# A change to a kernel

A Trainium2 kernel in raw Bass. Each change is traced through the code before it is run; then its result is given, and at the end why.

## The inputs

From the reference program:

~~~python
D_MODEL = 1024
BATCH = 1
SEQ = 2048
DEPTH = 1
D_MIX = D_MODEL
D_POOL = D_MIX // 2
POOL_WINDOWS = (2, 4, 8, 16)
N_POOL_GROUPS = len(POOL_WINDOWS)
POOL_GROUP = D_POOL // N_POOL_GROUPS
D_CONV = D_MIX - D_POOL
CONV_WIDTH = 3
D_PROJ = D_POOL + 3 * D_CONV
N_EXPERTS = 16
N_EXPERT_GROUPS = 4
EXPERTS_PER_GROUP = N_EXPERTS // N_EXPERT_GROUPS
TOP_K = 2
D_EXPERT = D_MODEL // 2
EXPERT_BLOCK = 128
ALPHA = float((2 * DEPTH) ** 0.25)
BETA = float((8 * DEPTH) ** -0.25)
LN_EPS = 1e-5
kernel_name = "hybrid_pool_conv_grouped_moe_deepnorm"
_drawn_inputs = setup_inputs
def setup_inputs(seed: int = 0) -> dict:
    key = jax.random.key(seed)
    ks = jax.random.split(key, 20)
    f32 = jnp.float32
    nrm = lambda k, shape: jax.random.normal(k, shape, f32)
    return {
        "x": nrm(ks[0], (BATCH, SEQ, D_MODEL)),
        "ln_in_g": 1.0 + 0.02 * nrm(ks[1], (D_MODEL,)),
        "ln_in_b": 0.02 * nrm(ks[2], (D_MODEL,)),
        "w_in": nrm(ks[3], (DEPTH, D_MODEL, D_PROJ)) * D_MODEL ** -0.5,
        "pool_w": nrm(ks[4], (DEPTH, N_POOL_GROUPS, POOL_GROUP, POOL_GROUP)) * POOL_GROUP ** -0.5,
        "pool_scale": 1.0 + 0.1 * nrm(ks[5], (DEPTH, D_POOL)),
        "conv_w": nrm(ks[6], (DEPTH, CONV_WIDTH, D_CONV)) * CONV_WIDTH ** -0.5,
        "conv_b": 0.02 * nrm(ks[7], (DEPTH, D_CONV)),
        "w_out": nrm(ks[8], (DEPTH, D_MIX, D_MODEL)) * (D_MIX ** -0.5 * BETA),
        "ln1_g": 1.0 + 0.02 * nrm(ks[9], (DEPTH, D_MODEL)),
        "ln1_b": 0.02 * nrm(ks[10], (DEPTH, D_MODEL)),
        "w_router": nrm(ks[11], (D_MODEL, N_EXPERTS)) * D_MODEL ** -0.5,
        "router_bias": 0.01 * nrm(ks[12], (N_EXPERTS,)),
        "exp_w1": nrm(ks[13], (DEPTH, N_EXPERTS, D_MODEL, D_EXPERT)) * D_MODEL ** -0.5,
        "exp_w3": nrm(ks[14], (DEPTH, N_EXPERTS, D_MODEL, D_EXPERT)) * D_MODEL ** -0.5,
        "exp_w2": nrm(ks[15], (DEPTH, N_EXPERTS, D_EXPERT, D_MODEL)) * (D_EXPERT ** -0.5 * BETA),
        "ln2_g": 1.0 + 0.02 * nrm(ks[16], (DEPTH, D_MODEL)),
        "ln2_b": 0.02 * nrm(ks[17], (DEPTH, D_MODEL)),
    }
def setup_inputs(seed=0):
    import zlib
    import numpy as np
    out = dict(_drawn_inputs(seed))
    spreads = {}
    factors = {}
    for name, (base, spread) in spreads.items():
        noise = np.random.default_rng([zlib.crc32(name.encode()), seed]).standard_normal(out[name].shape)
        drawn = base * np.exp(spread * noise) if base else spread * noise
        out[name] = __import__('jax').numpy.asarray(drawn.astype(out[name].dtype))
    for name, factor in factors.items():
        out[name] = (out[name] * factor).astype(out[name].dtype)
    return out
~~~

## The kernel

This version passes the check below. Parts that the changes do not touch are left out, as marked.

~~~python
from contextlib import ExitStack
import numpy as np
import concourse.bass as bass
import concourse.mybir as mybir
F32 = mybir.dt.float32
F32R = mybir.dt.float32r
F16 = mybir.dt.float16
I32 = mybir.dt.int32
U32 = mybir.dt.uint32
ACT = mybir.ActivationFunctionType
ALU = mybir.AluOpType
AX = mybir.AxisListType
P = 128
SEQ = 2048
D = 1024
KT = D // P
CHUNK = 512
NCH = SEQ // CHUNK
# ... lines 19 to 21 left out
NG = len(WINDOWS)
# ... lines 23 to 28 left out
FT = DE // P
ALPHA = float(2.0 ** 0.25)
EPS = 1e-5
UNIT = 2048
RING = 8
RING1 = 4
CU = 12
# ... lines 36 to 40 left out
COLS = NE * CAP
NONE = float(SEQ)
ROW = D + NE
# ... lines 44 to 47 left out
class Chain:
    def __init__(self, eng, sem):
        self.eng, self.sem, self.n = eng, sem, 0
    def mark(self, ins):
        ins.then_inc(self.sem, 1)
# ... lines 53 to 56 left out
    def link(self, ins):
        self.need(self.mark(ins))
def carry(eng, sem):
    eng.sem_inc(sem, 1)
def build(nc, x, ln_in_g, ln_in_b, w_in, pool_w, pool_scale, conv_w, conv_b, w_out, ln1_g, ln1_b,
          w_router, router_bias, exp_w1, exp_w3, exp_w2, ln2_g, ln2_b, out):
    h0_dram = nc.dram_tensor("h0_scratch", (SEQ, D), F32).ap()
    def h0_tile(tile):
        return h0_dram[tile * P:(tile + 1) * P, :]
    def h0_rows(tile):
# ... lines 67 to 72 stand in the diff
    w1_v = exp_w1[0].rearrange("(g i) (k p) f -> i g p k f", p=P, g=NEG)
    w3_v = exp_w3[0].rearrange("(g i) (k p) f -> i g p k f", p=P, g=NEG)
    w2_v = exp_w2[0].rearrange("(g i) (k p) n -> i g p k n", p=P, g=NEG)
    with ExitStack() as ctx:
        def sb(name, shape, dt=F32):
            return ctx.enter_context(nc.sbuf_tensor(name, shape, dt))
        def sem(name):
            return ctx.enter_context(nc.semaphore(name))
# ... lines 81 to 84 left out
        ring_hi = sb("ring_hi", [P, RING, UNIT], F32R)
        ring_hi_end = nc.sbuf_base
        ring_at = ring_hi_end - 4 * RING * UNIT
        ring_lo = sb("ring_lo", [P, RING, UNIT], F32R)
        ring_lo_end = nc.sbuf_base
        stage = sb("stage", [P, 2, UNIT])
        ident = sb("ident", [P, P])
# ... lines 92 to 113 left out
        LOW = ARENA - (EU - 2) * UNIT
# ... lines 115 to 132 left out
        assert m.at <= arena_at + 4 * (LOW + UNIT)
        g_in = m("g_in", [P, D])
# ... lines 135 to 142 stand in the diff
        sum_b = m("sum_b", [P, HIST + CHUNK])
        sum_b_at = m.at - 4 * (HIST + CHUNK)
# ... lines 145 to 151 left out
        ps = m("ps", [P, NG])
        pw_raw = h1t[:, 0:NG, :]
        class Routing:
            def __init__(self, c, work, keep, rows, cols):
# ... lines 156 to 248 left out
        e = Place(ring_hi_end - 4 * (RING - EU) * UNIT, ring_hi_end)
# ... lines 250 to 253 left out
        e = Place(ring_lo_end - 4 * (RING - EU) * UNIT, ring_lo_end)
        arow = e("arow", [P, D])
        orow = e("orow", [P, D])
        acc = [ctx.enter_context(nc.psum_tensor(f"acc{i}", [P, 512], F32)) for i in range(4)]
        aux = ctx.enter_context(nc.psum_tensor("aux", [P, 512], F32))
        tp = [ctx.enter_context(nc.psum_tensor(f"tp{i}", [P, 4, P], F32)) for i in range(2)]
        logits = ctx.enter_context(nc.psum_tensor("logits", [P, 512], F32))
        first_banks = [tp, [a[:].rearrange("p (q t) -> p q t", t=P) for a in acc[2:4]], tp,
                       [a[:].rearrange("p (q t) -> p q t", t=P) for a in (aux, logits)]]
        x0_banks = [aux[:].rearrange("p (q t) -> p q t", t=P), acc[2][:].rearrange("p (q t) -> p q t", t=P)]
# ... lines 264 to 266 left out
        mix_v = [a[:, RING1 + 2:RING, :].rearrange("p u (k t) -> p (u k) t", t=CHUNK) for a in (ring_hi, ring_lo)]
        s_gin = sem("ln_in_g_loaded")
# ... lines 269 to 275 stand in the diff
        s_lo0 = sem("first_unit_half_lo")
        s_lo = sem("unit_lo")
# ... lines 278 to 290 left out
        s_free = [sem(f"sec_{n}_free") for n in ("c", "u", "v")] + [s_cv]
        s_z = sem("z_ready")
# ... lines 293 to 301 stand in the diff
        s_res = sem("res_taken")
        s_hres = [sem(f"hres_in{t}") for t in range(TPC)]
# ... lines 304 to 327 left out
        s_taken = sem("lists_taken")
# ... lines 329 to 369 left out
        def bc(ap, n=P):
            return ap.rearrange("(a d) -> a d", a=1).to_broadcast([n, ap.shape[0]])
# ... lines 372 to 378 stand in the diff
                    for i in range(2):
                        sp.dma_start(dst[:, :, i], w_in_v[:, :, s0 + i, j // 2, :]).then_inc(s_stage[j % 2], 16)
# ... lines 381 to 388 stand in the diff
            x_first(1)
            sp.dma_start(g_in[:], bc(ln_in_g)).then_inc(s_gin, 16)
# ... lines 391 to 402 stand in the diff
                v = (w1_v, w3_v, w2_v)[j // 2]
                kts = v.shape[3] // 2
                src = v[ex // NEG, ex % NEG, :, (j % 2) * kts:(j % 2 + 1) * kts, :]
                dst = staged(j)[:, 0, :].rearrange("p (k c) -> p k c", k=kts)
                sp.dma_start(dst, src).then_inc(s_stage[j], 16)
            for j in (0, 1, 4, 2, 3, 5):
                if j < 2:
# ... lines 410 to 416 stand in the diff
                load_expert(0, j)
            for ex in range(1, NE):
                for j in range(EU):
                    if ex == 1 and j == 2:
                        sp.wait_ge(s_gat, 32)
                    sp.wait_ge(s_elo[j // 2], (ex - 1) * 2 + j % 2 + 1)
                    load_expert(ex, j)
        @block.tensor
        def _(pe):
            def three(dst, w_hi, w_lo, x_hi, x_lo, start, stop):
                nc.tensor.matmul(dst, w_hi, x_hi, start=start, stop=False)
                nc.tensor.matmul(dst, w_hi, x_lo, start=False, stop=False)
                return nc.tensor.matmul(dst, w_lo, x_hi, start=False, stop=stop)
            def unit_cols(slot, lo, n):
                return [a[:, slot, lo:lo + n] for a in (ring_hi, ring_lo)]
            def section(slot, which, bank, cols=slice(0, CHUNK), ks=range(KT)):
                for k in ks:
                    w = unit_cols(slot, (2 * k + which) * P, P)
                    mm = three(acc[bank][:, cols], *w, ht_v[0][:, k, cols], ht_v[1][:, k, cols], k == 0, k == KT - 1)
                return mm
            def first_units():
                for h in range(2):
                    pe.wait_ge(s_trlo, 4 * h + 4)
                    cols = slice(h * 2 * P, (h + 1) * 2 * P)
                    for j in range(2):
                        for which in range(2):
                            bank = 2 * j + which
# ... lines 444 to 451 left out
                            mm = section(j, which, bank, cols, range(KT // 2, KT))
                            if h == 1:
                                mm.then_inc(s_sec[bank], 1)
                            elif bank == 2:
                                tr_tile(2)
            def transpose_h(rows, banks):
                by_k = rows.rearrange("p (c k) -> p k c", k=KT)
                for b in range(2):
                    for q in range(4):
                        mm = nc.tensor.transpose(banks[b][:, q, :], by_k[:, 4 * b + q, :], ident[:])
                    mm.then_inc(s_tr, 1)
            def transpose_tile(rows, sem_out, banks=tp):
                for b in range(2):
                    for q in range(4):
                        k = 4 * b + q
                        mm = nc.tensor.transpose(banks[b][:, q, :], rows[:, k * P:(k + 1) * P], ident[:])
                    mm.then_inc(sem_out, 1)
            def tr_tile(t):
                pe.wait_ge(s_h, t + 1)
# ... lines 471 to 487 stand in the diff
                    pe.wait_ge(s_h1tc, (c * TPC + t) * 2)
                transpose_tile(hres[:, t, :], s_h1t)
            def route_tile(c, t):
                pe.wait_ge(s_h1tc, (c * TPC + t + 1) * 2)
                tile = (c * TPC + t)
                dst = logits[:, bass.ds(tile * NE, NE)]
                for k in range(KT):
                    mm = nc.tensor.matmul(dst, h1t[:, k, :], wr[:, k, :], start=(k == 0), stop=(k == KT - 1))
                mm.then_inc(s_log, 1)
            LAST = NCH - 1
            second = logits[:, NT * NE + (TPC + 1) * NE:NT * NE + (TPC + 1) * NE + 1]
            before = logits[:, NT * NE:NT * NE + TPC * NE]
            counts = logits[:, NT * NE + TPC * NE:NT * NE + (TPC + 1) * NE]
            def ranks(c, last=False):
# ... lines 502 to 512 left out
                mm = nc.tensor.matmul(before, upper[:], rm[:].rearrange("p t e -> p (t e)"), start=False, stop=True)
                if last:
                    nc.tensor.matmul(counts, ones[:], seen[:], start=True, stop=False)
                    for t in range(TPC):
                        mm = nc.tensor.matmul(counts, ones[:], rm[:, t, :], start=False, stop=t == TPC - 1)
                mm.then_inc(s_pre, 1)
# ... lines 519 to 524 left out
            def h1_last(t, k):
                mm = nc.tensor.transpose(last_banks[t % 2][k // 4][:, k % 4, :], hres[:, t, k * P:(k + 1) * P], ident[:])
                if k % 4 == 3:
                    mm.then_inc(s_h1t, 1)
            def route_last(t, k):
# ... lines 530 to 532 left out
                mm = nc.tensor.matmul(logits[:, tile * NE:(tile + 1) * NE], (h1t, h1t_b)[t % 2][:, k, :], wr[:, k, :],
                                      start=(k == 0), stop=(k == KT - 1))
                if k == KT - 1:
                    mm.then_inc(s_log, 1)
# ... lines 537 to 540 left out
            def second_column():
                pe.wait_ge(s_hot2, 1)
                for t in range(TPC):
                    mm = nc.tensor.matmul(second, rt[LAST].hot_r[:, 0, t, :], col_2[:, t:t + 1],
                                          start=t == 0, stop=t == TPC - 1)
                mm.then_inc(s_lst2, 1)
            def list_tiles(c):
                if c == LAST:
                    pe.wait_ge(s_xtlo, 2)
                for k in range(2):
                    pe.wait_ge(s_hot, 2 * c + k + 1)
                    for t in range(TPC):
                        mm = nc.tensor.matmul(aux[:, k * COLS:(k + 1) * COLS], rt[c].hot_r[:, k, t, :],
                                              rt[c].hot_c[:, k, t, :], start=t == 0, stop=t == TPC - 1)
                mm.then_inc(s_lst, 1)
            def chunk(c, first, last):
                if first:
                    first_units()
                for j in range(2 if first else 0, 8):
                    g = j // 2
                    pe.wait_ge(s_lo, c * CU + j + 1)
# ... lines 562 to 564 left out
                    for which in range(2):
                        sct = (j % 2) * 2 + which
                        if g == 0 and not first:
                            pe.wait_ge(s_res, c * 2 * TPC - TPC + sct + 1)
                        if g > 0:
                            pe.wait_ge(s_free[sct], c * NG + g)
# ... lines 571 to 578 stand in the diff
                        if 2 <= j < 6:
                            h1_tile(c - 1, j - 2)
                def half(j, t, n, b):
                    for a in range(2):
                        for q in range(2):
                            k = 4 * a + 2 * b + q
                            w = [mix_v[i][:, k, t * P:(t + 1) * P] for i in range(2)]
                            xs = unit_cols(j % RING1, (2 * a + q) * 512, 512)
                            mm = three(acc[t][:], *w, *xs, b == 0 and a == 0 and q == 0, b == 1 and a == 1 and q == 1)
                    if b == 1:
                        mm.then_inc(s_out, 1)
                    return mm
# ... lines 591 to 597 stand in the diff
                    for t in range(TPC):
                        if j == 8:
                            pe.wait_ge(s_free[t], (c + 1) * NG)
# ... lines 601 to 608 stand in the diff
                            ranks(c - 1)
                    if b == 0:
                        mm.then_inc(s_used, 1)
                    if last and j == 9:
                        list_tiles(c - 1)
                if last:
                    pe.wait_ge(s_lo, c * CU + CU)
                    for t in range(TPC):
# ... lines 617 to 620 left out
                        if t == TPC - 1:
                            pe.wait_ge(s_res, c * 2 * TPC + TPC + 3)
                            pe.wait_ge(s_taken, c)
# ... lines 624 to 651 left out
            def up(e_of, which, used):
                for h in range(2):
                    pe.wait_ge(s_elo[which], e_of * 2 + h + 1)
                    for q in range(4):
                        k = 4 * h + q
                        xs = unit_cols(2 * which + h, q * 512, 512)
                        mm = three(acc[which][:], xt_hi[:, k, :], xt_lo[:, k, :], *xs,
                                   k == 0, k == KT - 1)
                mm.then_inc(used, 1)
            def down_first(parts):
                for k, n in parts:
                    pe.wait_ge(s_elo[2], k // 2 + 1)
                    xs = unit_cols(4 + k // 2, k % 2 * 1024 + n * 512, 512)
                    mm = three(acc[2 + n][:], ht_hi[:, k, :], ht_lo[:, k, :], *xs, k == 0, k == FT - 1)
                return mm
            def down(e_of, between=None):
                for h in range(2):
# ... lines 669 to 671 left out
                    for q in range(2):
                        k = 2 * h + q
                        for n in range(2):
                            xs = unit_cols(4 + h, q * 1024 + n * 512, 512)
                            mm = three(acc[2 + n][:], ht_hi[:, k, :], ht_lo[:, k, :], *xs,
                                       k == 0, k == FT - 1)
                mm.then_inc(s_w2, 1)
            def down_last():
                for h in range(2):
                    pe.wait_ge(s_elo[2], (NE - 1) * 2 + h + 1)
                for n in range(2):
                    for k in range(FT):
                        xs = unit_cols(4 + k // 2, (k % 2) * 1024 + n * 512, 512)
                        mm = three(acc[n][:], xt_hi[:, k, :], xt_lo[:, k, :], *xs, k == 0, k == FT - 1)
                    mm.then_inc((s_y0, s_w2)[n], 1)
            def hid_tile(b, bank=aux[:].rearrange("p (q t) -> p q t", t=P)):
# ... lines 688 to 690 left out
                for q in range(FT):
                    mm = nc.tensor.transpose(bank[:, q, :], hid[:, q * P:(q + 1) * P], ident[:])
                mm.then_inc(s_htr, 1)
# ... lines 694 to 708 left out
            for k in range(TPC, KT):
                mm = up_first(k)
            mm.then_inc(s_w1, 1)
# ... lines 712 to 764 left out
        def _(act):
            def split_hi(slot_in, landed, slot):
                act.wait_ge(s_stage[slot_in], landed)
                nc.scalar.copy(ring_hi[:, slot:slot + 1, :], staged(slot_in)).then_inc(s_hi, 1)
# ... lines 769 to 780 stand in the diff
                    elif j < 9:
                        q = (j - 1) // 2
# ... lines 783 to 787 left out
                split_hi(slot_in, landed, ja % RING1)
            def tr_hi(c, t):
                for b in range(2):
# ... lines 791 to 799 stand in the diff
            def route_exp(c):
                act.wait_ge(s_ex, c + 1)
                nc.scalar.activation(rt[c].prob[:], rt[c].shift[:], ACT.Exp).then_inc(s_exd, 1)
            def h1t_copy(c, t):
                if c >= 1 and t == 0:
                    act.wait_ge(s_lst, c)
                for b in range(2):
                    act.wait_ge(s_h1t, (c * TPC + t) * 2 + b + 1)
                    nc.scalar.copy(h1t[:, 4 * b:4 * b + 4, :], tp[b][:]).then_inc(s_h1tc, 1)
# ... lines 809 to 819 left out
            def load_consts():
                with nc.allow_non_contiguous_dma(reason="small vectors by channel"):
                    act.dma_start(cw[:], conv_w[0].rearrange("w (g p) -> p w g", p=P)).then_inc(s_const, 16)
                    act.dma_start(cb[:], conv_b[0].rearrange("(g p) -> p g", p=P)).then_inc(s_const, 16)
                    act.dma_start(ps[:], pool_scale[0].rearrange("(g p) -> p g", p=P)).then_inc(s_const, 16)
                act.dma_start(pw_raw, pool_w[0].rearrange("g c d -> c g d")).then_inc(s_const, 16)
                act.dma_start(wr[:], w_router.rearrange("(k p) e -> p k e", p=P)).then_inc(s_const, 16)
                act.dma_start(g_1[:], bc(ln1_g[0])).then_inc(s_const, 16)
                act.dma_start(b_1[:], bc(ln1_b[0])).then_inc(s_const, 16)
# ... lines 829 to 841 stand in the diff
                        alpha_h1(c - 1, j - 4)
                    if not first and 5 <= j < 9:
                        res_load(c, j - 5)
                    if j < 8 and j % 2 == 0:
                        if g > 0:
                            conv_mix_hi(c, g - 1)
                        if not (first and g == 0):
                            act.wait_ge(s_cv, c * NG + g)
# ... lines 850 to 860 stand in the diff
                        if not (first and g == 0):
                            act.wait_ge(s_pool, c * NG + g)
                        nc.scalar.copy(vext[:, HIST:], acc[2][:]).then_inc(s_free[2], 1)
                        act.wait_ge(s_pool, c * NG + g + 1)
                        nc.scalar.copy(mix_v[0][:, g, :], sum_a[:, HIST:]).then_inc(s_pohi, 1)
# ... lines 866 to 873 left out
                    if j == 8:
# ... lines 875 to 877 left out
                        if not first:
# ... lines 879 to 882 left out
            act.wait_ge(s_stage[0], 32)
            nc.scalar.copy(ring_hi[:, 0, 0:UNIT // 2], stage[:, 0, 0:UNIT // 2]).then_inc(s_hi0, 1)
            tr_hi(0, 1)
            nc.scalar.copy(ring_hi[:, 0, UNIT // 2:], stage[:, 0, UNIT // 2:]).then_inc(s_hi, 1)
# ... lines 887 to 895 left out
            def x_hi_0():
                for h in range(2):
                    act.wait_ge(s_xt, h + 1)
                    nc.scalar.copy(xt0_hi[:, 4 * h:4 * h + 4, :], x0_banks[h]).then_inc(s_xthi, 1)
                nc.scalar.copy(gate_0, xg_0[:, D:D + 1]).then_inc(s_gcol, 1)
# ... lines 901 to 922 left out
            def x_hi(b):
                for h in range(2):
                    act.wait_ge(s_xt, b * 2 + h + 1)
                    nc.scalar.copy(xt_hi[:, 4 * h:4 * h + 4, :], tp[h][:]).then_inc(s_xthi, 1)
            def gate_col(b, e_of):
                act.wait_ge(s_gat, b * 16 + 16)
                nc.scalar.copy(gate[:, bass.ds(b, 1)], xg[:, bass.ds(e_of + D, 1)]).then_inc(s_gcol, 1)
            def hid_hi(b):
                act.wait_ge(s_htr, b + 1)
                bank = hid_0[:] if isinstance(b, int) and b == 0 else aux[:].rearrange("p (k t) -> p k t", t=P)
                nc.scalar.copy(ht_hi[:], bank).then_inc(s_hthi, 1)
            def silu(b):
# ... lines 935 to 937 left out
                bank = acc[3] if isinstance(b, int) and b == 0 else acc[0]
                nc.scalar.activation(act_a[:], bank[:], ACT.Silu).then_inc(s_silu, 1)
# ... lines 940 to 1003 left out
        def _(dve):
            ch = Chain(dve, s_dve)
            V = nc.vector
            def split_lo(slot_in, count, slot):
                dve.wait_ge(s_hi, count)
                hi, lo = (a[:, slot:slot + 1, :] for a in (ring_hi, ring_lo))
                V.tensor_tensor(lo, staged(slot_in), hi.bitcast(F32), ALU.subtract).then_inc(s_lo, 1)
            def unit_ahead(c, j, last):
                ja = j + RING1 - 1
# ... lines 1013 to 1021 left out
            def norm_rows(n, rows, g, b, done, mv=mv, rstd=rstd):
# ... lines 1023 to 1026 left out
                V.scalar_tensor_tensor(out=rows, in0=rows, scalar=rstd[:], in1=b, op0=ALU.mult, op1=ALU.add).then_inc(done, 1)
            def ln_h(c, t, n):
                if isinstance(c, int) and c == 0:
                    rows = hres[:, t, :]
                    dve.wait_ge(s_x0[t], 16)
                else:
                    rows = hrow[:, t % 2, :]
# ... lines 1034 to 1036 left out
            def ln_h1(c, t, n):
                rows = hres[:, t, :]
# ... lines 1039 to 1049 left out
            def tr_lo(c, t):
                for b in range(2):
                    dve.wait_ge(s_trhi, (c * TPC + t) * 2 + b + 1)
                    cols = (slice(None), slice(4 * b, 4 * b + 4), slice(t * P, (t + 1) * P))
                    bank = first_banks[t] if isinstance(c, int) and c == 0 else tp
                    V.tensor_tensor(ht_v[1][cols], bank[b][:], ht_v[0][cols].bitcast(F32), ALU.subtract)\
                        .then_inc(s_trlo, 1)
            def z_rows(c, g):
# ... lines 1058 to 1060 left out
                V.tensor_tensor(zext[:, 2:], zext[:, 2:], acc[0][:], ALU.mult).then_inc(s_z, 1)
                dve.wait_ge(s_z, c * NG + g + 1)
                V.tensor_copy(zhist[:, g, :], zext[:, CHUNK:]).then_inc(s_free[0], 1)
            def pool_rows(c, g):
# ... lines 1065 to 1077 left out
                for i in range(levels):
                    dst = bufs[i % 2]
                    lo = 2 * k - 1
                    ch.link(V.tensor_tensor(dst[:, lo:n], src[:, lo:n], src[:, lo - k:n - k], ALU.add))
                    src, k = dst, 2 * k
                ch.mark(V.scalar_tensor_tensor(out=sum_a[:, 2 * HIST:], in0=src[:, 2 * HIST:], scalar=1.0 / w,
                                               in1=vext[:, 2 * HIST:], op0=ALU.mult, op1=ALU.subtract))
                ch.link(V.tensor_tensor(sum_a[:, HIST:2 * HIST], src[:, HIST:2 * HIST], edge[:, g, :], ALU.mult))
                ch.link(V.tensor_tensor(sum_a[:, HIST:2 * HIST], sum_a[:, HIST:2 * HIST], vext[:, HIST:2 * HIST], ALU.subtract))
                V.tensor_copy(vhist[:, g, :], vext[:, CHUNK:]).then_inc(s_pool, 1)
            def conv_rows(c, g):
                dve.wait_ge(s_zt, c * NG + g + 1)
                ch.link(V.scalar_tensor_tensor(out=cacc[:], in0=zext[:, 1:1 + CHUNK], scalar=cw[:, 1, g:g + 1],
                                               in1=cacc[:], op0=ALU.mult, op1=ALU.add))
                ch.link(V.scalar_tensor_tensor(out=cacc[:], in0=zext[:, 0:CHUNK], scalar=cw[:, 0, g:g + 1],
                                               in1=cacc[:], op0=ALU.mult, op1=ALU.add))
# ... lines 1094 to 1100 stand in the diff
            def conv_lo(c, g):
# ... lines 1102 to 1112 stand in the diff
                        dve.wait_ge(s_h, t + 1)
                    else:
                        dve.wait_ge(s_hres[t], c * 16)
                dve.wait_ge(s_out, c * 2 * TPC + n * TPC + t + 1)
                cols = hres[:, t, n * 512:(n + 1) * 512]
                V.scalar_tensor_tensor(out=cols, in0=cols, scalar=ALPHA, in1=acc[t][:], op0=ALU.mult,
                                       op1=ALU.add).then_inc(s_res, 1)
            def first_expert_lo(j):
                dve.wait_ge(s_ehi[j // 2], j % 2 + 1)
                V.tensor_tensor(ring_lo[:, j:j + 1, :], staged(j), ring_hi[:, j:j + 1, :].bitcast(F32),
                                ALU.subtract).then_inc(s_elo[j // 2], 1)
# ... lines 1124 to 1127 left out
            def route_shift(c):
                r = rt[c]
                lg = logits[:, c * TPC * NE:(c + 1) * TPC * NE].rearrange("p (t e) -> p t e", e=NE)
# ... lines 1131 to 1134 left out
            def route_wins(c):
                r = rt[c]
                te = [P, TPC, NE]
                if c == 0:
                    dve.wait_ge(s_const, 16 * N_CONST)
# ... lines 1140 to 1154 left out
            def route_mask(c):
# ... lines 1156 to 1169 left out
                V.scalar_tensor_tensor(out=tgi(r.mask), in0=r.glost[:].unsqueeze(3).to_broadcast(G4), scalar=-1.0,
                                       in1=tgi(r.top), op0=ALU.is_lt, op1=ALU.mult).then_inc(s_mask, 1)
# ... lines 1172 to 1175 left out
                V.tensor_tensor(r.gates[:].rearrange("p t (i g) -> p t g i", g=NEG), tgi(r.prob),
                                r.gden[:].unsqueeze(2).unsqueeze(3).to_broadcast(G4), ALU.mult).then_inc(s_gates, 1)
            def route_hots(c, last=False):
# ... lines 1179 to 1190 left out
                if last:
                    V.scalar_tensor_tensor(out=col_2[:], in0=r.col[:, 0, :], scalar=1.0,
                                           in1=ids[:, c * TPC:(c + 1) * TPC], op0=ALU.is_equal, op1=ALU.mult)
                    for t in range(TPC):
                        ins = V.tensor_scalar(r.hot_r[:, 0, t, :], iota_c[:, 0:P], r.row[:, 0, t:t + 1], None, ALU.is_equal)
                    ins.then_inc(s_hot2, 1)
                for k in range(2):
# ... lines 1198 to 1202 left out
                    for t in range(TPC):
                        if not (last and k == 0):
                            V.tensor_scalar(r.hot_r[:, k, t, :], iota_c[:, 0:P], r.row[:, k, t:t + 1], None, ALU.is_equal)
                        ins = V.tensor_scalar(r.hot_c[:, k, t, :], iota_c[:], r.col[:, k, t:t + 1],
                                              ids[:, c * TPC + t:c * TPC + t + 1], ALU.is_equal, ALU.mult)
                    ins.then_inc(s_hot, 1)
# ... lines 1209 to 1212 left out
            def take_lists(c):
                dve.wait_ge(s_lst, c + 1)
                flat = lists[:].rearrange("p k c -> p (k c)")
                V.tensor_tensor(flat, flat, aux[:], ALU.add).then_inc(s_taken, 1)
            def first_index():
                dve.wait_ge(s_taken, NCH - 1)
# ... lines 1219 to 1225 left out
            def chunk(c, first, last):
                n = [TPC if first else (c - 1) * 8 + 2 * TPC]
# ... lines 1228 to 1230 left out
                for j in range(CU):
# ... lines 1232 to 1239 left out
                    if j == 8 and not first:
# ... lines 1241 to 1243 left out
                    if j == 0 and c >= 2:
                        route_hots(c - 2)
# ... lines 1246 to 1261 stand in the diff
                        if g == 3 and first:
                            for gg, w in enumerate(WINDOWS):
                                ins = V.memset(edge[:, gg, :], 1.0 / w)
                            ch.link(ins)
                    if not first and j < 4:
# ... lines 1267 to 1269 left out
                    if not last:
                        if j in (5, 6):
                            ln_h(c + 1, j - 5, nth())
                        if j == 7:
                            h_turn(c + 1, 0)
# ... lines 1275 to 1281 stand in the diff
                                route_wins(c - 1)
                        if j == 9:
# ... lines 1284 to 1287 left out
                        if j == 10:
# ... lines 1289 to 1291 left out
                            if not first:
# ... lines 1293 to 1300 left out
                            residual(c, 1, 3)
                            unit_ahead(c, j, last)
# ... lines 1303 to 1309 stand in the diff
                            first_expert_lo(0)
                        if j == 10:
# ... lines 1312 to 1321 left out
            def x_lo_0():
                for h in range(2):
                    dve.wait_ge(s_xthi, h + 1)
                    V.tensor_tensor(xt0_lo[:, 4 * h:4 * h + 4, :], x0_banks[h], xt0_hi[:, 4 * h:4 * h + 4, :].bitcast(F32),
                                    ALU.subtract).then_inc(s_xtlo, 1)
# ... lines 1327 to 1335 left out
            V.tensor_tensor(ring_lo[:, 0, 0:UNIT // 2], stage[:, 0, 0:UNIT // 2], ring_hi[:, 0, 0:UNIT // 2].bitcast(F32),
                            ALU.subtract).then_inc(s_lo0, 1)
            tr_lo(0, 1)
            dve.wait_ge(s_hi, 1)
            V.tensor_tensor(ring_lo[:, 0, UNIT // 2:], stage[:, 0, UNIT // 2:], ring_hi[:, 0, UNIT // 2:].bitcast(F32),
                            ALU.subtract).then_inc(s_lo, 1)
# ... lines 1342 to 1350 left out
            for g, w in enumerate(WINDOWS):
                ins = V.tensor_scalar(edge[:, g, :], edge[:, g, :], float(w), None, ALU.min)
# ... lines 1353 to 1358 left out
            def x_lo(b):
                for h in range(2):
                    dve.wait_ge(s_xthi, b * 2 + h + 1)
                    V.tensor_tensor(xt_lo[:, 4 * h:4 * h + 4, :], tp[h][:], xt_hi[:, 4 * h:4 * h + 4, :].bitcast(F32),
                                    ALU.subtract).then_inc(s_xtlo, 1)
            def hid_rows(b):
# ... lines 1365 to 1370 left out
                V.scalar_tensor_tensor(out=hid[:], in0=act_a[:], scalar=col, in1=acc[1][:], op0=ALU.mult,
                                       op1=ALU.mult).then_inc(s_hid, 1)
            def hid_lo(b):
                dve.wait_ge(s_hthi, b + 1)
                bank = hid_0[:] if isinstance(b, int) and b == 0 else aux[:].rearrange("p (k t) -> p k t", t=P)
                V.tensor_tensor(ht_lo[:], bank, ht_hi[:].bitcast(F32),
                                ALU.subtract).then_inc(s_htlo, 1)
# ... lines 1378 to 1432 left out
            def final_sums(b):
# ... lines 1434 to 1439 left out
                for n in range(2):
                    cols = slice(n * 512, (n + 1) * 512)
                    ins = V.tensor_tensor(rrow[:, cols], srow[:, cols], acc[2 + n][:], ALU.add)
# ... lines 1443 to 1462 left out
            def final_last(b):
                dve.wait_ge(s_sgat, b * 16 + 16)
                dve.wait_ge(s_fm, b)
                for n in range(2):
# ... lines 1467 to 1474 left out
                    ins = V.bn_stats(fstats[:, n, :], srow[:, cols])
# ... lines 1476 to 1512 left out
            def turn_last(b, prev):
# ... lines 1514 to 1517 left out
                V.tensor_tensor(xt_lo[:, 0:FT, :], aux[:].rearrange("p (k t) -> p k t", t=P),
                                xt_hi[:, 0:FT, :].bitcast(F32), ALU.subtract).then_inc(s_htlo, 1)
# ... lines 1520 to 1532 left out
        def _(pool):
# ... lines 1534 to 1561 left out
            def gates_out(c):
                pool.wait_ge(s_gates, c + 1)
                carry(pool, s_pool_past)
                rows = h1_dram[c * CHUNK:(c + 1) * CHUNK, D:ROW].rearrange("(t p) e -> p t e", p=P)
                pool.dma_start(rows, rt[c].gates[:]).then_inc(s_gout, 16)
# ... lines 1567 to 1581 left out
            def x_load(c, t):
# ... lines 1583 to 1585 left out
                elif not (isinstance(c, int) and c == 1):
# ... lines 1587 to 1595 left out
            def chunk(c, first, last):
                n = TPC if first else (c - 1) * 8 + 2 * TPC
                if not last:
# ... lines 1599 to 1605 stand in the diff
                        h1_norm(c - 1, t, n)
                        n = n + 1
                if not last:
# ... lines 1609 to 1618 left out
                    if not first:
# ... lines 1620 to 1796 left out
~~~

## The check

Each version is built for the chip and then run in the instruction-level simulator with its race detector on. The run must end, and the outputs must be finite and agree with the reference within bounds. A version can fail by a data race, a semaphore race, a deadlock, NaN or inf, wrong values, a read of memory that it has not written, or a refusal by the build. The simulator fills memory that was never written with NaN and refuses most reads of bytes that still belong to an earlier tile.

## Change 1, to the kernel above

~~~diff
--- before.py
+++ after.py
@@ -67,6 +67,7 @@
         return h0_tile(tile).rearrange("(a r) (b f) -> (r b) a f", r=SUB, b=QUARTERS)
     h1_dram = nc.dram_tensor("h1_scratch", (SEQ, ROW), F32).ap()
     sum_dram = nc.dram_tensor("sum_scratch", (SEQ, D), F32).ap()
+    mapped_dram = nc.dram_tensor("mapped_out_scratch", (CU - 8, P, UNIT // 2), F32).ap()
     x_rows, out_rows = x[0], out[0]
     w_in_v = w_in[0].rearrange("(p k) (s g c) -> p k s g c", p=P, s=4, g=NG)
     w_out_v = w_out[0].rearrange("(a b r p) (n c) -> p b n a r c", p=P, a=2, b=2, n=2)
@@ -135,8 +136,7 @@
         g_in_at = m.at - 4 * D
         b_in = m("b_in", [P, D])
         hrow = m("hrow", [P, 2, D])
-        pw_hi = m("pw_hi", [P, NG, P], F32R)
-        pw_lo = m("pw_lo", [P, NG, P], F32R)
+        pw_t = m("pw_t", [P, NG, P])
         vext = m("vext", [P, HIST + CHUNK])
         sum_a = m("sum_a", [P, HIST + CHUNK])
         sum_a_at = m.at - 4 * (HIST + CHUNK)
@@ -269,7 +269,11 @@
         s_bin = sem("ln_in_b_loaded")
         s_const = sem("const_loaded")
         s_cset = sem("const_set")
-        s_pw = sem("pool_w_split")
+        s_pwt = sem("pool_w_transposed")
+        s_pw = sem("pool_w_scaled")
+        s_wm = sem("out_rows_mapped")
+        s_wmc = sem("mapped_rows_copied")
+        s_wmst = sem("mapped_rows_stored")
         s_stage = [sem(f"stage{j}_in") for j in range(EU)]
         s_hi = sem("unit_hi")
         s_hi0 = sem("first_unit_half_hi")
@@ -293,9 +297,6 @@
         s_zt = sem("conv_last_tap")
         s_pool = sem("pooled")
         s_pohi = sem("pooled_hi_done")
-        s_polo = sem("pooled_lo_done")
-        s_pm = sem("pool_mapped")
-        s_pmhi = sem("pool_mix_hi")
         s_cvhi = sem("conv_mix_hi")
         s_mix = sem("mix_lo")
         s_out = sem("out_acc")
@@ -372,7 +373,10 @@
         N_CONST = 8
         @block.sync
         def _(sp):
-            def load_mixer(j):
+            def mapped_out(u):
+                sp.wait_ge(s_wmc, u + 1)
+                sp.dma_start(mapped_dram[u], stage[:, u % 2, 0:UNIT // 2]).then_inc(s_wmst, 16)
+            def load_mixer(j, first=False):
                 if j < 8:
                     s0 = 2 if j % 2 == 0 else 0
                     dst = stage[:, j % 2, :].rearrange("p (k s c) -> p k s c", k=KT, s=2)
@@ -381,8 +385,11 @@
                 else:
                     n, b = divmod(j - 8, 2)
                     dst = stage[:, j % 2, :].rearrange("p (a r c) -> p a r c", a=2, r=2)
-                    for i in range(2):
-                        sp.dma_start(dst[:, i], w_out_v[:, b, n, i]).then_inc(s_stage[j % 2], 16)
+                    if first:
+                        sp.dma_start(dst[:, 0], w_out_v[:, b, n, 0]).then_inc(s_stage[j % 2], 16)
+                    else:
+                        sp.dma_start(stage[:, j % 2, 0:UNIT // 2], mapped_dram[j - 8]).then_inc(s_stage[j % 2], 16)
+                    sp.dma_start(dst[:, 1], w_out_v[:, b, n, 1]).then_inc(s_stage[j % 2], 16)
             def x_first(t):
                 sp.dma_start(hres[:, t, :], x_rows[t * P:(t + 1) * P, :]).then_inc(s_x0[t], 16)
             x_first(0)
@@ -391,12 +398,18 @@
             sp.dma_start(b_in[:], bc(ln_in_b)).then_inc(s_bin, 16)
             for j in range(CU):
                 if j >= 2:
+                    if j >= 10:
+                        mapped_out(j - 10)
+                        sp.wait_ge(s_wmst, 16 * (j - 9))
                     sp.wait_ge(s_lo, j - 1)
-                load_mixer(j)
+                load_mixer(j, True)
                 if j < 2:
                     x_first(j + 2)
             for c in range(1, NCH):
                 for j in range(CU):
+                    if c == 1 and j < 2:
+                        mapped_out(2 + j)
+                        sp.wait_ge(s_wmst, 16 * (3 + j))
                     sp.wait_ge(s_lo, c * CU + j - 1)
                     load_mixer(j)
             def load_expert(ex, j):
@@ -410,7 +423,6 @@
                     sp.wait_ge(s_lo, MU - 1 + j)
                 elif j == 4:
                     sp.wait_ge(s_mix, 2 * NCH * NG)
-                    sp.wait_ge(s_pmhi, NCH * NG)
                 elif j == 5:
                     sp.wait_ge(s_taken, NCH - 1)
                     sp.wait_ge(s_gout, 16 * (NCH - 1))
@@ -471,17 +483,21 @@
                 if t >= 2:
                     pe.wait_ge(s_trlo, 4)
                 transpose_h(hres[:, t, :], first_banks[t])
-            def pool_map(c, g):
-                if isinstance(c, int) and c == 0 and g == 0:
-                    pe.wait_ge(s_pw, 2)
-                    pe.wait_ge(s_const, 16 * N_CONST)
-                pe.wait_ge(s_polo, c * NG + g + 1)
-                if not (isinstance(c, int) and c == 0 and g == 0):
-                    pe.wait_ge(s_mix, (c * NG + g) * 2)
-                if c >= 2 and g == 0:
-                    pe.wait_ge(s_taken, c - 1)
-                three(aux[:], pw_hi[:, g, :], pw_lo[:, g, :], mix_v[0][:, g, :], mix_v[1][:, g, :], True, True)\
-                    .then_inc(s_pm, 1)
+            def pool_turn():
+                pe.wait_ge(s_const, 16 * N_CONST)
+                for g in range(NG):
+                    mm = nc.tensor.transpose(aux[:, g * P:(g + 1) * P], pw_raw[:, g, :], ident[:])
+                mm.then_inc(s_pwt, 1)
+            def map_out(j):
+                u = j - 8
+                pe.wait_ge(s_pw, 1)
+                if u > 0:
+                    pe.wait_ge(s_wmc, u)
+                pe.wait_ge(s_stage[j % 2], (j // 2 + 1) * 32)
+                rows = stage[:, j % 2, :].rearrange("p (a r c) -> p a r c", a=2, r=2)
+                for q, bank in enumerate((aux, logits)):
+                    mm = nc.tensor.matmul(bank[:], pw_t[:, 2 * (u % 2) + q, :], rows[:, 0, q, :], start=True, stop=True)
+                mm.then_inc(s_wm, 1)
             def h1_tile(c, t):
                 pe.wait_ge(s_h1, c * TPC + t + 1)
                 if t >= 1:
@@ -571,8 +587,10 @@
                         section(slot, which, sct).then_inc(s_sec[sct], 1)
                     if j == 0 and c >= 2:
                         list_tiles(c - 2)
-                    if j % 2 == 0 and g > 0:
-                        pool_map(c, g - 1)
+                    if first and j == 2:
+                        pool_turn()
+                    if first and j >= 4:
+                        map_out(j + 4)
                     if not first:
                         if 3 <= j < 7:
                             route_tile(c - 1, j - 3)
@@ -591,7 +609,7 @@
                 for j in range(8, 10 if last else CU):
                     n, b = divmod(j - 8, 2)
                     if j == 8:
-                        pe.wait_ge(s_mix, (c * NG + 3) * 2)
+                        pe.wait_ge(s_mix, (c * NG + 2) * 2)
                     if j == 9:
                         pe.wait_ge(s_mix, (c * NG + 4) * 2)
                     pe.wait_ge(s_lo, c * CU + j + 1)
@@ -601,8 +619,6 @@
                         if j == 10:
                             pe.wait_ge(s_res, c * 2 * TPC + t + 1)
                         mm = half(j, t, n, b)
-                        if j == 8 and t == 1:
-                            pool_map(c, 3)
                         if last and j == 9 and t == 0:
                             ranks(c - 1)
                         if j == 11 and t == 1 and c >= 1:
@@ -769,12 +785,20 @@
             def split_hi_expert(ex, j):
                 act.wait_ge(s_stage[j], (ex + 1) * 16 + (MU // 2 * 32 if j < 2 else 0))
                 nc.scalar.copy(ring_hi[:, j:j + 1, :], staged(j)).then_inc(s_ehi[j // 2], 1)
+            def map_copy(u):
+                act.wait_ge(s_wm, u + 1)
+                for q, bank in enumerate((aux, logits)):
+                    ins = nc.scalar.copy(stage[:, u % 2, q * 512:(q + 1) * 512], bank[:])
+                ins.then_inc(s_wmc, 1)
+                act.wait_ge(s_wmc, u + 1)
             def unit_ahead(c, j, last):
                 ja = j + RING1 - 1
                 if ja >= CU and last:
                     return
                 slot_in = ja % 2
                 landed = (c * (CU // 2) + (ja // 2) + 1) * 32
+                if isinstance(c, int) and c == 0 and ja >= 8:
+                    map_copy(ja - 8)
                 if not (isinstance(c, int) and c == 0 and j == 0):
                     if j == 0:
                         act.wait_ge(s_out, c * 2 * TPC)
@@ -791,9 +815,6 @@
                     act.wait_ge(s_tr, (c * TPC + t) * 2 + b + 1)
                     bank = first_banks[t] if isinstance(c, int) and c == 0 else tp
                     nc.scalar.copy(ht_v[0][:, 4 * b:4 * b + 4, t * P:(t + 1) * P], bank[b][:]).then_inc(s_trhi, 1)
-            def pool_mix_hi(c, g):
-                act.wait_ge(s_pm, c * NG + g + 1)
-                nc.scalar.activation(mix_v[0][:, g, :], aux[:], ACT.Copy, scale=ps[:, g:g + 1]).then_inc(s_pmhi, 1)
             def conv_mix_hi(c, g):
                 act.wait_ge(s_cv, c * NG + g + 1)
                 nc.scalar.copy(mix_v[0][:, NG + g, :], cacc[:]).then_inc(s_cvhi, 1)
@@ -829,13 +850,16 @@
                 act.dma_start(bias_bc[:], bc(router_bias)).then_inc(s_const, 16)
             def chunk(c, first, last):
                 for j in range(CU):
-                    if j == 9:
-                        pool_mix_hi(c, 3)
                     unit_ahead(c, j, last)
                     g = j // 2
                     if first and j == 1:
                         act.wait_ge(s_const, 16 * N_CONST)
-                        nc.scalar.copy(pw_hi[:], pw_raw).then_inc(s_pw, 1)
+                    if first and j == 3:
+                        act.wait_ge(s_pwt, 1)
+                        for gg in range(NG):
+                            ins = nc.scalar.activation(pw_t[:, gg, :], aux[:, gg * P:(gg + 1) * P], ACT.Copy,
+                                                       scale=ps[:, gg:gg + 1])
+                        ins.then_inc(s_pw, 1)
                     if not first and 3 <= j < 7:
                         h1t_copy(c - 1, j - 3)
                     if not first and 4 <= j < 8:
@@ -850,11 +874,9 @@
                         act.wait_ge(s_sec[1], c * NG + g + 1)
                         nc.scalar.copy(zext[:, 2:], acc[1][:]).then_inc(s_free[1], 1)
                     if j < 8 and j % 2 == 1:
-                        if g > 0:
-                            pool_mix_hi(c, g - 1)
                         act.wait_ge(s_z, c * NG + g + 1)
                         if not (first and g == 0):
-                            act.wait_ge(s_mix, (c * NG + g) * 2 - 1)
+                            act.wait_ge(s_mix, (c * NG + g) * 2)
                         nc.scalar.activation(cacc[:], zext[:, 2:], ACT.Identity, scale=cw[:, 2, g:g + 1],
                                              bias=cb[:, g:g + 1]).then_inc(s_zt, 1)
                         act.wait_ge(s_sec[2], c * NG + g + 1)
@@ -1094,7 +1116,7 @@
             def pooled_split(c, g):
                 dve.wait_ge(s_pohi, c * NG + g + 1)
                 V.tensor_tensor(mix_v[1][:, g, :], sum_a[:, HIST:], mix_v[0][:, g, :].bitcast(F32),
-                                ALU.subtract).then_inc(s_polo, 1)
+                                ALU.subtract).then_inc(s_mix, 1)
             def gate_rows(c, g):
                 dve.wait_ge(s_sec[3], c * NG + g + 1)
                 V.tensor_tensor(cacc[:], cacc[:], acc[3][:], ALU.mult).then_inc(s_cv, 1)
@@ -1102,11 +1124,6 @@
                 dve.wait_ge(s_cvhi, c * NG + g + 1)
                 V.tensor_tensor(mix_v[1][:, NG + g, :], cacc[:], mix_v[0][:, NG + g, :].bitcast(F32),
                                 ALU.subtract).then_inc(s_mix, 1)
-            def pool_mix_lo(c, g):
-                dve.wait_ge(s_pmhi, c * NG + g + 1)
-                V.scalar_tensor_tensor(out=mix_v[1][:, g, :], in0=aux[:], scalar=ps[:, g:g + 1],
-                                       in1=mix_v[0][:, g, :].bitcast(F32), op0=ALU.mult,
-                                       op1=ALU.subtract).then_inc(s_mix, 1)
             def residual(c, n, t):
                 if n == 0:
                     if isinstance(c, int) and c == 0:
@@ -1246,16 +1263,11 @@
                     if j == 1 and c >= 2:
                         take_lists(c - 2)
                     g = j // 2
-                    if first and j == 1:
-                        dve.wait_ge(s_pw, 1)
-                        V.tensor_tensor(pw_lo[:], pw_raw, pw_hi[:].bitcast(F32), ALU.subtract).then_inc(s_pw, 1)
                     if j < 8 and j % 2 == 0:
                         z_rows(c, g)
                         if g > 0:
                             conv_lo(c, g - 1)
                     if j < 8 and j % 2 == 1:
-                        if g > 0:
-                            pool_mix_lo(c, g - 1)
                         pool_rows(c, g)
                         conv_rows(c, g)
                         pooled_split(c, g)
@@ -1275,7 +1287,6 @@
                         if j == 8:
                             conv_lo(c, 3)
                             tr_lo(c + 1, 0)
-                            pool_mix_lo(c, 3)
                             unit_ahead(c, j, last)
                             h_turn(c + 1, 1)
                             if not first:
@@ -1303,7 +1314,6 @@
                     else:
                         if j == 8:
                             conv_lo(c, 3)
-                            pool_mix_lo(c, 3)
                             route_wins(c - 1)
                             route_mask(c - 1)
                         if j == 9:
@@ -1599,7 +1609,7 @@
                     x_load(c + 1, 0)
                     x_load(c + 1, 1)
                 if first:
-                    pool.wait_ge(s_pw, 2)
+                    pool.wait_ge(s_pwt, 1)
                     route_consts()
                 if not first:
                     for t in range(TPC):
~~~

### Trace

1. The diff, in order.
- New DRAM tensor `mapped_dram`, shape (4, 128, 1024).
- `pw_hi`/`pw_lo` become one F32 `pw_t`, so later arena buffers move down 2048 bytes.
- Semaphores: `s_polo`, `s_pm` and `s_pmhi` go; `s_pwt`, `s_wm`, `s_wmc` and `s_wmst` arrive; `s_pw` changes meaning.
- SP: `mapped_out`, `load_mixer(j, first)`, new waits, and the expert unit 4 wait on `s_pmhi` removed.
- PE: `pool_map` goes; `pool_turn` (aux) and `map_out` (aux, logits) arrive; the j == 8 threshold drops to `(c * NG + 2) * 2`.
- ACT: `map_copy` in `unit_ahead`, `pw_t` scaling at j == 3, `pool_mix_hi` removed, cacc threshold moved.
- DVE: `pooled_split` increments `s_mix`; `pool_mix_lo` and the `pw_lo` block are removed.
- Pool waits `s_pwt` 1 instead of `s_pw` 2.

2. Is the algebra right? `pw_raw[:, g, :]` is [c, d]. Its transpose puts d on partitions in aux, and `scale=ps[:, gg:gg + 1]` then multiplies row d by the scale of channel d. `map_out` computes `pw_t.T @ rows`, giving out[c, n] = sum over d of w[c, d] * ps[d] * w_out[d, n], which is the old map and scale folded into the out weights. For u = 0..3, `divmod(u, 2)` gives b = u % 2; `w_out_v` with a = 0 selects row group 2b + r, and the stationary slice is `2 * (u % 2) + q`. These agree. `half` uses k = 4a + 2b + q, so a = 0 reads pooled rows of group 2b + q against the mapped half. Correct.

3. Operand legality. Transposes are fp32 with 128 columns each, together 512 columns, one bank. `map_out` has stationary `pw_t` F32 and moving `stage` F32, 512 columns into one bank. ACT may read PSUM and write SBUF. `pw_raw` was subtracted by DVE without a bitcast, so it is taken as F32. Semaphores grow by one net; DRAM scratch is 2 MiB. Nothing here is illegal.

4. Are aux and logits free for chunk 0? `first_banks[3]` places tile 3 there. `first_units` at h = 1 waits `s_trlo` 8, i.e. both halves of four tiles, before `pool_turn` at j = 2. `map_out(8)` waits `s_pw` 1, after the scaling reads aux. Later units wait `s_wmc` u. The Trainium skill's PSUM page says two engines on one bank and quadrant at once collide; these waits keep PE writes and ACT reads apart.

5. After the last map: `map_copy(3)` runs in ACT j = 8 (ja = 11), before `split_hi` of unit 11. PE at chunk 0, j = 11 waits `s_lo` 12, which follows that split. Chunk 1's `route_tile` writes to logits come later. Closed.

6. Stage slots. Unit 8 lands in stage 0, and PE waits `s_stage[0]` >= (8//2+1)*32 = 160: five loads of 32. PE reads; `s_wm` 1; ACT overwrites the first 1024 elements, waits its own `s_wmc` 1, then splits. DVE follows `s_hi`. SP at j = 10 issues `mapped_out(0)`, waits `s_wmst` 16, waits `s_lo` 9, then overwrites stage 0. At j = 11 the counts are 32 and 10; at c = 1, j = 0 they are 48 and 11; at j = 1 they are 64 and 12. Every mapped store has therefore landed before chunk 1's first read of `mapped_dram`. The waits use full DMA increments, as the DMA page of the Trainium skill requires. Each later load still posts two DMAs, 32 in total.

7. Does the new ring of waits close on itself? PE j = 4 finishes unit 4's sections, then needs load 8, hence `s_lo` 7: unit 6, split ahead in iteration 3, which needs PE only through unit 3. PE j = 5 needs load 9, hence unit 7, iteration 4. PE j = 6 does its sections, then needs load 10: `mapped_out(0)` from ACT j = 5 plus unit 8's low split in DVE iteration 5. That needs PE's unit 4 sections, already issued. ACT j = 6 needs `s_wm` 2, from PE j = 5. PE j = 7 needs load 11: `s_wmc` 2 and unit 9, iteration 6. ACT j = 8 needs `s_wm` 4 from PE j = 7. Each need points backwards. No cycle appears; the exact slot-release lines are left out.

8. The thresholds on `s_mix`. The DVE order is now pooled 0 (1), conv 0 (2), pooled 1 (3), conv 1 (4), pooled 2 (5), conv 2 (6), pooled 3 (7), conv 3 (8). PE j = 8 has b = 0, using k = 0, 1, 4, 5: value 4 per chunk covers them. j = 9 uses 2, 3, 6, 7 and waits 8. The cacc overwrite for g needs conv g-1, number 2g, which is exactly the new wait; the old `- 1` would have been short. `s_mix` has a single incrementing engine.

9. Waits that left with removed blocks. DVE no longer waits `s_pw`, which had carried `s_const`. The read of `cw` in `conv_rows(0, 0)` follows `s_zt` 1, incremented by ACT after its j == 1 wait on `16 * N_CONST`. Closed transitively. PE waits the constants itself in `pool_turn`.

10. Does aux lose its guard against the lists? `pool_map` had waited `s_taken`. `list_tiles(1)` in chunk 3 waits `s_hot` 3, raised by `route_hots(1)` on DVE at chunk 3, j = 0, after `take_lists(0)` at chunk 2, j = 1. DVE is strict FIFO per the TensorE page of the Trainium skill, so the aux read precedes. `list_tiles(2)` at chunk 3, j = 9 follows `s_mix` 32, after `take_lists(1)`. Closed.

11. `pw_raw` shares h1t. The first `h1t_copy` is in chunk 1, after ACT waited `s_pwt`; Pool's `route_consts` waits the same semaphore, raised by the last transpose. `route_consts` itself is left out.

12. Expert unit 4: the dropped `s_pmhi` guarded ACT's mapped reads of `ps`, which are gone from the last chunk. Remaining ACT reads of sum_a and cacc precede `s_mix` 32. The 2048-byte shift changes what the overlays cover; those placement lines are left out, which leaves some risk but no shown fault.

13. mix_v rows for a new chunk are still guarded by ACT's `s_out` wait at j = 0. `mix_v[1]` is written after `s_pohi`.

14. Forecast: the riskiest new access is ACT writing mapped rows over `stage` while PE, DVE and the store use it; `s_wm`, `act.wait_ge(s_wmc, u + 1)` and `s_wmst` with `s_lo` order it. The printed lines point to a pass, with unseen arena overlays as the residual doubt.

Verdict before the run: it passes the check (chance of passing: 84 in 100).

### Result

The version deadlocked.

~~~text
DeadlockException: Deadlock detected!
simulate(): machine quiescent with 46 timeline(s) still parked — deadlock:
  core 0 I-1286: parked on SemWait { wait: SyncWait { sync_type: semaphore, id: 157, ant_name: Some("res_taken"), wait_mode: sem_ge_imm, wait_value: Some(2), wait_reg: None }, receive_overhead_ns: 29 }
  core 0 I-1304: parked on Device
~~~

## Trying a fix

The message parks an instruction on `res_taken` >= 2. The printed wait with that value is PE's `pe.wait_ge(s_res, c * 2 * TPC + t + 1)` at chunk 0, j = 10, t = 1, so PE is a victim. The fault is on ACT. `unit_ahead` sets `ja = j + RING1 - 1`, which is j + 3. In chunk 0 it returns early only for `last`, so j = 9, 10, 11 give ja = 12, 13, 14, units of chunk 1. The added guard `ja >= 8` admits them. `map_copy(4)` then waits `s_wm` 5, but `map_out` runs for j = 4 to 7 only and raises it to 4. ACT stops at j = 9; DVE likely waits for ACT's later work before the second residual. The repair must limit the mapped copy to units 8 to 11, at this guard, since no fifth mapping exists.

~~~diff
--- before.py
+++ after.py
@@ -798,5 +798,5 @@
                 slot_in = ja % 2
                 landed = (c * (CU // 2) + (ja // 2) + 1) * 32
-                if isinstance(c, int) and c == 0 and ja >= 8:
+                if isinstance(c, int) and c == 0 and 8 <= ja < CU:
                     map_copy(ja - 8)
                 if not (isinstance(c, int) and c == 0 and j == 0):
~~~

With the upper bound, ACT makes exactly four mapped copies, matching four `s_wm` and four `s_wmc` increments and SP's waits up to 64 on `s_wmst`. ACT then reaches the split of chunk 1's first unit, whose load needs only counts that are met. No space or semaphore is added. The remaining risk is a fault that the stop hid in later chunks: overlays moved by the 2048-byte shift, or reuse of aux and logits. The printed waits cover the latter, so a pass is more likely. Chance of passing: 82 in 100.

The patched version passed the check.

The run confirms that the bound ends the stall and that the rest passes the simulator's check; the patched version was not run on a chip. It does not confirm the order in DVE, which the try guessed from left-out lines. The patch cures the fault and adds no order. The mapping and all its copies of real units stay, so nothing of the change is given up.

## Why change 1 failed

The code's own count decides the case: a wait for at least a count passes only if the increments that the program makes add up to that count. Before the change the look-ahead into chunk 1 was safe, because its waits in `unit_ahead` are for PE's work in chunk 0 and for loads and splits that continue in the next chunk. The mapping exists in chunk 0 alone. A chip would hang too, since an unsatisfiable semaphore wait is a cause of hangs that the Trainium skill's debugging page names.

The trace in hindsight. Step 5 took `map_copy(3)` at ACT j = 8 as the end of the copies, and step 7 stopped its ACT walk there, concluding "Each need points backwards. No cycle appears". Both assumed without checking that the guard `ja >= 8` ends with the four units. One more trip, j = 9, would have shown otherwise, and all the lines for it are printed. The fault is also not a cycle but a count that is never reached, which the search for backward needs was not set up to find.

The counts in steps 6 and 8 hold on recount.

To carry over. When a look-ahead index such as `j + RING1 - 1` gates a new wait with only a lower bound, run the loop to its last trip and compare the highest value waited for with what all the increments add up to.
